# A change to a kernel

A Trainium2 kernel in raw Bass. Each change is traced through the code before it is run; then its result is given, and at the end why.

## The inputs

From the reference program:

~~~python
D_MODEL = 1024
BATCH = 1
SEQ = 512
DEPTH = 1
PLE_DIM = 256
HEAD_DIM = 64
D_CONF = 3 * D_MODEL // 8
D_SHORT = 3 * D_MODEL // 8
D_POOL = D_MODEL - D_CONF - D_SHORT
D_IN = 2 * D_CONF + 3 * D_SHORT + D_POOL
IN_SPLITS = tuple(int(v) for v in np.cumsum([D_CONF, D_CONF, D_SHORT, D_SHORT, D_SHORT]))
CONF_KERNEL = 31
SHORT_KERNEL = 3
POOL_WINDOWS = (2, 4, 8, 16)
N_POOL_GROUPS = len(POOL_WINDOWS)
POOL_GROUP = D_POOL // N_POOL_GROUPS
N_EXPERTS = 32
TOP_K = 4
D_EXPERT = D_MODEL
SWIGLU_LIMIT = 7.0
SWIGLU_ALPHA = 1.702
MOE_BLOCK = 128
LN_EPS = 1e-5
DEEPNORM_ALPHA = float((2 * DEPTH) ** 0.25)
DEEPNORM_BETA = float((8 * DEPTH) ** -0.25)
ATTN_WIDTH = D_MODEL // 2
ATTN_HEADS = 8
ATTN_HEAD_DIM = ATTN_WIDTH // ATTN_HEADS
DILATED_PAIRS = ((128, 1), (512, 4), (2048, 16))
ATTN_BLOCK = 128
ROPE_THETA = 10000.0
HGRN_WIDTH = D_MODEL - ATTN_WIDTH
HGRN_EXPAND = 128
HGRN_HEADS = HGRN_WIDTH // HGRN_EXPAND
HGRN_CHUNK = 16
NORM_EPS = 1e-6
def setup_inputs(seed=0):
    out = dict(first_inputs(seed))
    for name, value in second_inputs(seed + 1).items():
        if name != "x":
            out[name + "_2"] = value
    return out
def setup_inputs(seed=0):
    import zlib
    import numpy as np
    out = dict(_drawn_inputs(seed))
    spreads = {}
    factors = {'conv_a_b': 2.698,
     'ln_a_b': 3.908,
     'router_b': 2.71,
     'b_gate_up': 7.932,
     'b_down': 5.238,
     'norm1_w_2': 4.296,
     'hgrn_norm_w_2': 6.846,
     'norm2_w_2': 13.47,
     'final_norm_w_2': 7.444}
    for name, (base, spread) in spreads.items():
        noise = np.random.default_rng([zlib.crc32(name.encode()), seed]).standard_normal(out[name].shape)
        drawn = base * np.exp(spread * noise) if base else spread * noise
        out[name] = __import__('jax').numpy.asarray(drawn.astype(out[name].dtype))
    for name, factor in factors.items():
        out[name] = (out[name] * factor).astype(out[name].dtype)
    return out
~~~

## The kernel

This version passes the check below. Parts that the changes do not touch are left out, as marked.

~~~python
from contextlib import ExitStack
import numpy as np
import concourse.bass as bass
from concourse import mybir
ALU = mybir.AluOpType
ACT = mybir.ActivationFunctionType
AX = mybir.AxisListType
F32 = mybir.dt.float32
F32R = mybir.dt.float32r
I32 = mybir.dt.int32
U32 = mybir.dt.uint32
P = 128
S = 512
# ... lines 14 to 22 left out
E = 32
TOPK = 4
# ... lines 25 to 30 left out
CAP = 96
BLOCKS = (S * TOPK + E * (CAP - 1)) // CAP
TABLE = BLOCKS + 4
LEAST_BLOCKS = -(-S * TOPK // CAP)
MAX_PER_EXPERT = -(-S // CAP)
META = 64
NB_META = 57
META_T = META - 1
META_LAST = META - 2
CHUNKS = 2
ROUNDS = 3
GU_PIECES = 8
PIECES = 12
ORDER = [0, 1, 10, 11, 2, 3, 4, 5, 6, 7, 8, 9]
PLACE = [ORDER.index(i) for i in range(PIECES)]
# ... lines 46 to 66 left out
CH = 4096
# ... lines 68 to 83 left out
for _name, _n in (("conv_a_w", NC_T * CONV_A), ("conv_a_b", NC_T), ("ln_a_g", NC_T), ("ln_a_b", NC_T),
                  ("conv_b_w", NC_T * CONV_B), ("pool_scale", 2), ("ln1_g", KT), ("ln1_b", KT),
                  ("norm1", KT), ("norm2", KT), ("hg_norm", HG_HEADS), ("lb", 2 * HG_HEADS),
                  ("eps", 2), ("expert", 1)):
# ... lines 88 to 99 left out
    def wait(self, but=0):
        self.eng.wait_ge(self.sem, self.base + self.n - but)
def build(nc, a):
    ctx = ExitStack()
    with ctx:
# ... lines 105 to 109 left out
        with ExitStack() as alias:
            ring_r = [alias.enter_context(nc.sbuf_tensor(f"ring_r{n}", [P, w], F32R)) for n, w in enumerate(parts)]
# ... lines 112 to 124 left out
        meta = sb("meta", [1, META], I32)
        small = sb("small", [P, 128])
        bank = [ctx.enter_context(nc.psum_tensor(f"bank{i}", [P, 512], F32)) for i in range(8)]
# ... lines 128 to 131 left out
        def ring_at(at, n, of=None):
# ... lines 133 to 140 left out
        ones = cst[:, P:2 * P]
        before = cst[:, 2 * P:3 * P]
        xT = v(0, KT * S).rearrange("p (k t) -> p k t", k=KT)
        x_hi = ring_at(5 * CH, KT * S, ring_r).rearrange("p (k t) -> p k t", k=KT)
        x_lo = ring_at(4 * CH, KT * S, ring_r).rearrange("p (k t) -> p k t", k=KT)
# ... lines 146 to 158 left out
        AV, AG, CG, BV, BG, PL = [0, 2, 4], [1, 3, 5], [6, 8, 10], [7, 9, 11], [14, 15, 16], [12, 13]
# ... lines 160 to 186 left out
        bias_wide = v(12288, 4 * 512)
        bias_row = v(4096, 4 * 512)[CAP:CAP + 1, :]
# ... lines 189 to 198 left out
        raw_w = [ring_at(n * HW, HW) for n in range(PIECES)]
        w_lo = [ring_at(n * HW, HW, ring_r) for n in range(PIECES)]
# ... lines 201 to 252 left out
        on = c2[:, 2 * S:6 * S].rearrange("p (j c) -> p j c", j=TT)
# ... lines 254 to 277 left out
        names = """xT_in consts_in xtok_in start_in ln_rows_in late_in table_zeroed h_out scattered y_out z_ready z_evac
            pads_ready conv_ready sq_ready mean_ready var_ready std_ready ln_a_ready sgl_ready pool_in_ready
            pool_ready short_ready zhi_done zlo_done lgT_ready pool_out_ready mixT_ready mix_ready mix_evac v1_ready s1_ready hn_ready hT_done_a
            hT_done_v hnT_ready h_ready router_ready mask_ready pos_ready e_ready meta_ready dest_ready
            gm_ready gT_ready GT_ready bdn_parts pleg_ready plep_ready ple_parts ple_evac bdn_ready bdn_done idx_in sum_begun
            idx_kept tok_kept rows_in bias_in bias_spread seeded hi_done lo_done used gate_done
            sig_done act_ready xt_ready x_hi x_lo turned act_hi act_lo y_copied row_sel_ready sums_ready c2_in s2_ready x2_ready ss_ready
# ... lines 285 to 292 left out
        raw_in = [sem(f"raw_in{n}") for n in range(PIECES)]
# ... lines 294 to 305 left out
        def after(b, s):
            return b * PIECES + (s + 1)
# ... lines 308 to 323 left out
        def out_rows(eng, n):
            q = 2 - n
            eng.wait_ge(chunk_in[q], 16 * (PRE_SLOT.count(q) + len(range(q, HALVES, RING2)) + 1))
            return slot(q).rearrange("p (k c) -> p k c", k=KT)
        def bdn_bank(g):
            return bank[3] if g == 6 else bank[5 * (g % 2)]
        def xt_bank(b, q):
            return bank[6 + q] if isinstance(b, int) and b == 0 else bank[4 + q]
        def ffn_used(f):
            return 2 * f + 2 if f < FFN_T else 2 * FFN_T + (f - FFN_T) + 1
        block = ctx.enter_context(nc.Block())
        @block.sync
        def _(sp):
            x_rows = a["xT"].rearrange("p (k t) -> p k t", k=KT)
            sp.dma_start(xT[:, 0:2, :], x_rows[:, 0:2, :]).then_inc(s["start_in"], 16)
            sp.dma_start(slot(0)[:, 0:CH // 4], a["wd"][0, :, 0:CH // 4]).then_inc(s["start_in"], 16)
            sp.dma_start(xT[:, 2:KT, :], x_rows[:, 2:KT, :]).then_inc(s["xT_in"], 16)
            sp.dma_start(slot(0)[:, CH // 4:CH // 2], a["wd"][0, :, CH // 4:CH // 2]).then_inc(s["xT_in"], 16)
            sp.dma_start(slot(0)[:, CH // 2:CH], a["wd"][0, :, CH // 2:CH]).then_inc(chunk_in[0], 16)
            for n in range(1, PRE):
                if n == 2:
                    sp.wait_ge(s["consts_in"], 16 * 9)
                if n in pre_used:
                    sp.wait_ge(s[pre_used[n][0]], pre_used[n][1])
                sp.dma_start(slot(PRE_SLOT[n])[:, 0:chunk_cols(n)], a["wd"][n, :, 0:chunk_cols(n)])\
                  .then_inc(chunk_in[PRE_SLOT[n]], 16)
            sp.wait_ge(s["meta_ready"], 3)
            T = sp.value_load(meta[0:1, META_T:META_T + 1], min_val=LEAST_BLOCKS, max_val=BLOCKS)
# ... lines 352 to 360 stand in the diff
                    elif i == 6:
                        sp.wait_ge(s["plep_ready"], 2 * TT)
                    elif i == 7:
                        sp.wait_ge(s["bdn_ready"], 2 * TT)
                    elif i == 8:
# ... lines 366 to 371 stand in the diff
            sp.dma_start(rowvec[:, D:2 * D], a["rows"][3:4, :].broadcast_to([P, D])).then_inc(s["ln_rows_in"], 16)
            def more_loads(b):
                with sp.If(b[0] < T):
                    block_loads(b[0], False)
                    if b[1:]:
                        more_loads(b[1:])
            with sp.Fori(1, BLOCKS, ROUNDS) as b:
                more_loads([b + q for q in range(ROUNDS)])
            for n in range(HALVES):
                if n < RING2:
                    sp.wait_ge(s["used"], last * PIECES + (PLACE[2 * n + 1] + 1))
                else:
                    sp.wait_ge(s[post_used[n - RING2][0]], post_used[n - RING2][1])
                sp.dma_start(p_raw[n % RING2], a["wp"][n]).then_inc(chunk_in[n % RING2], 16)
                if n == 1:
                    sp.wait_ge(s["y_out"], last * 16)
                    for i in range(TT):
                        sp.dma_start(acc[:, i, :], sum_dram[i * P:(i + 1) * P, :]).then_inc(sum_in[i], 16)
                if n == 2:
                    sp.wait_ge(s["used"], last * PIECES + (PLACE[7] + 1))
                    sp.dma_start(token_row[0:CAP, :], a["tokens"].broadcast_to([CAP, S])).then_inc(s["late_in"], 16)
                    sp.dma_start(c2[:, S:4 * S], a["c2"]).then_inc(s["c2_in"], 16)
                    sp.dma_start(lmask, a["lmask"].rearrange("p (l s) -> p l s", l=8)).then_inc(s["c2_in"], 16)
            for n in range(2):
                sp.wait_ge(s["vt_ready"], 4 + 4 * n)
                sp.dma_start(slot(2 - n), a["wo"][n]).then_inc(chunk_in[2 - n], 16)
            for f in range(FFN_HALVES):
                if f == 0:
                    sp.wait_ge(s["vt_ready"], 8)
                elif f == 2:
                    sp.wait_ge(s["sc_done"], HEADS * TT)
                    sp.wait_ge(s["oT_ready"], TT)
                elif f >= FRAW:
# ... lines 405 to 418 left out
        def _(pool):
# ... lines 420 to 425 left out
            pool.dma_start(slot_dram.rearrange("(p n) o -> p (n o)", p=CAP).bitcast(I32), a["table0"]).then_inc(s["table_zeroed"], 16)
            pool.wait_ge(s["ln_rows_in"], 32)
            for i in range(TT):
                pool.wait_ge(s["hn_ready"], TT)
                pool.tensor_tensor(acc[:, i, :], hn[:, i, :], rowvec[:, 0:D], ALU.mult).then_inc(s["h_ready"], 1)
                pool.wait_ge(s["h_ready"], 2 * i + 1)
                pool.tensor_tensor(acc[:, i, :], acc[:, i, :], rowvec[:, D:2 * D], ALU.add).then_inc(s["h_ready"], 1)
                pool.wait_ge(s["h_ready"], 2 * i + 2)
                pool.dma_start(h_dram[i * P:(i + 1) * P, :], acc[:, i, :]).then_inc(s["h_out"], 16)
            pool.wait_ge(s["table_zeroed"], 16)
            pool.wait_ge(s["dest_ready"], 1)
            for i in range(TT):
                for k in range(TOPK):
                    c = i * TOPK + k
                    pool.indirect_dma_start(slot_dram, bass.IndirectOffsetOnAxis(ap=dest[:, c:c + 1], axis=0),
                                            pairs[:, 4 * c:4 * c + 4], None).then_inc(s["scattered"], 16)
            pool.wait_ge(s["scattered"], 16 * TT * TOPK)
            pool.dma_start(places_row, slot_dram.rearrange("(p n) o -> p (n o)", p=CAP)).then_inc(s["idx_in"], 16)
            pool.wait_ge(s["idx_in"], 16)
            pool.wait_ge(s["h_out"], 16 * TT)
            pool.wait_ge(s["meta_ready"], 3)
            T = pool.value_load(meta[0:1, META_T:META_T + 1], min_val=LEAST_BLOCKS, max_val=BLOCKS)
            def wait_counted(name, value):
                pool.wait_ge(s[name], value)
                pool.sem_inc(s["pool_waited"], 1)
            def gather(b):
                pool.tensor_copy(idx_tok[0:CAP, :], places[0:CAP, bass.ds(b, 1), 1]).then_inc(s["tok_kept"], 1)
                wait_counted("tok_kept", b + 1)
# ... lines 454 to 460 stand in the diff
                pool.partition_broadcast(bias_wide, bias_row).then_inc(s["bias_spread"], 1)
            def keep_rows(b):
                pool.tensor_copy(idx_row[0:CAP, :], places[0:CAP, bass.ds(b, 1), 0]).then_inc(s["idx_kept"], 1)
                pool.tensor_copy(gate_cur[0:CAP, :], places[0:CAP, bass.ds(b, 1), 2].bitcast(F32)).then_inc(s["idx_kept"], 1)
            def rows_out(b):
                wait_counted("y_copied", b * 2 + 2)
                wait_counted("idx_kept", b * 2 + 2)
                pool.indirect_dma_start(sum_dram, bass.IndirectOffsetOnAxis(ap=idx_row[0:CAP, :], axis=0),
                                        y_sb[0:CAP, :], None, bounds_check=S + CAP - 1, compute_op=ALU.add)\
# ... lines 470 to 481 stand in the diff
            for i in range(TT):
                if i == TT - 1:
                    pool.wait_ge(s["pleg_ready"], 2 * TT)
                    step(pool.memset(spare_cols.bitcast(F32), 0.0))
                if i == 0:
                    wait_counted("rows_in", 16)
                    spread_bias(0, True)
                pool.wait_ge(s["bdn_done"], 2 * i + 2)
                pool.dma_start(sum_dram[i * P:(i + 1) * P, :], acc[:, i, :]).then_inc(s["sum_begun"], 16)
            block_pool(0, True)
            pool.wait_ge(s["sum_begun"], 16 * TT)
            def more_pool(b):
                with pool.If(b[0] < T):
                    block_pool(b[0], False)
                    if b[1:]:
                        more_pool(b[1:])
            with pool.Fori(1, BLOCKS, ROUNDS) as b:
                more_pool([b + q for q in range(ROUNDS)])
            def head_queries(h):
                lo = (h % 2) * DH
                other = DH - lo
                if h < 2:
                    pool.wait_ge(s["rot_done"], 1 if h == 0 else 8)
                    step(pool.memset(q_only[h][other:other + DH, :], 0.0))
                else:
                    pool.wait_ge(s["sc_ready"], TT * (h - 1))
                pool.tensor_copy(q_only[h % 2][lo:lo + DH, :], qkT[lo:lo + DH, h // 2, :]).then_inc(s["q_ready"], 1)
# ... lines 509 to 511 left out
        def _(act):
# ... lines 513 to 522 left out
            def z_hi(c):
                chunk(act, c)
                act.activation(zw_hi[c], zw_raw[c], ACT.Copy).then_inc(s["zhi_done"], 1)
            act.wait_ge(s["xT_in"], 32)
            act.activation(x_hi[:, 0:KT // 2, :], xT[:, 0:KT // 2, :], ACT.Copy).then_inc(s["zhi_done"], 1)
            act.activation(x_hi[:, KT // 2:KT, :], xT[:, KT // 2:KT, :], ACT.Copy).then_inc(s["zhi_done"], 1)
            z_hi(1)
            for j in range(17):
# ... lines 531 to 534 left out
                act.activation(dst, bank[j % 4][:, :], ACT.Sigmoid if j in AG else ACT.Copy).then_inc(s["z_evac"], 1)
# ... lines 536 to 541 left out
            for rows in WO_ROWS:
                for n in range(2):
                    chunk(act, 5 + n)
                    act.activation(wo_hi[n][:, rows], wo_raw[n][:, rows], ACT.Copy).then_inc(s["zhi_done"], 1)
            def mix_hi(k):
                act.activation(mixT_hi[k], mixT[k], ACT.Copy).then_inc(s["zhi_done"], 1)
# ... lines 548 to 551 left out
            act.activation(rs_a, bank[5][:, :], ACT.Sqrt, bias=eps_ln, scale=1.0 / C_CONF).then_inc(s["std_ready"], 1)
            for i in range(2):
                act.wait_ge(s["pool_out_ready"], i + 1)
                act.activation(z[:, PL[i], :], bank[6 + i][:, :], ACT.Copy, scale=pcol("pool_scale", i))\
# ... lines 556 to 565 left out
            for i in range(TT):
                act.wait_ge(s["v1_ready"], i + 1)
                act.activation(rstd[:, i:i + 1], mva[:, i, 1:2], ACT.Sqrt, bias=eps_ln).then_inc(s["s1_ready"], 1)
# ... lines 569 to 571 left out
            for k in range(0, KT, 2):
                act.wait_ge(s["hnT_ready"], k + 1)
                act.activation(hT[:, k, :], bank[k][:, :], ACT.Identity, bias=pcol("ln1_b", k), scale=pcol("ln1_g", k))\
                   .then_inc(s["hT_done_a"], 1)
            act.wait_ge(s["router_ready"], 1)
            act.activation(lgT[0:E, :], bank[0][0:E, :], ACT.Copy).then_inc(s["lgT_ready"], 1)
            act.wait_ge(s["e_ready"], 1)
            act.activation(gate[:, :, :], gate[:, :, :], ACT.Exp).then_inc(s["e_ready"], 1)
            def split_hi(b, s_, first=False, end=None):
                landed(act, b, s_)
                if end is not None:
                    act.wait_ge(s["used"], after(end, PIECES + s_ - 4))
                elif not first or s_ >= 8:
                    act.wait_ge(s["used"], after(b, s_ - 4))
                elif s_ == 1:
                    act.wait_ge(s["plep_ready"], 2 * TT)
                    act.wait_ge(s["ple_evac"], 6)
                elif s_ == 4:
                    act.wait_ge(s["bdn_ready"], 2 * TT)
                elif s_ == 5:
                    act.wait_ge(s["ple_evac"], 2 * TT)
                elif s_ == 6:
                    act.wait_ge(s["used"], after(0, 1))
                elif s_ == 7:
                    act.wait_ge(s["used"], after(0, 4))
                act.activation(w_hi[pair(first, s_)], raw_w[ORDER[s_]], ACT.Copy)\
                   .then_inc(s["hi_done"], counted(first or end is not None, s_))
            def ple_gate(g):
                act.wait_ge(s["pleg_ready"], g + 1)
                if g >= 4:
                    act.wait_ge(s["ple_evac"], g - 3)
                act.activation(sgate[g % 4], bank[1 + g % 2][:, :], ACT.Sigmoid)
                act.wait_ge(s["plep_ready"], g + 1)
                act.activation(pproj[g % 4], bank[3 + g % 2][:, :], ACT.Copy).then_inc(s["ple_parts"], 1)
            act.wait_ge(s["h_ready"], 2 * TT)
            act.wait_ge(s["hnT_ready"], KT)
            def gathered_hi(b):
                act.wait_ge(s["xt_ready"], b + 1)
                for q in range(2):
# ... lines 611 to 620 stand in the diff
                if g == 2:
                    act.wait_ge(s["gT_ready"], 1)
                    act.activation(GT, bank[6][:, :], ACT.Copy).then_inc(s["GT_ready"], 1)
# ... lines 624 to 632 stand in the diff
                   .then_inc(s["sig_done"], 1)
            def turned_hi(b, c):
                act.wait_ge(s["turned"], b * CHUNKS + (c + 1))
# ... lines 636 to 657 stand in the diff
                for n in range(2):
                    act.activation(y_sb[0:CAP, n * 512:(n + 1) * 512], bank[6 + n][0:CAP, :], ACT.Copy,
                                   scale=gate_cur[0:CAP, :]).then_inc(s["y_copied"], 1)
            def first_chunk(b, first=False):
                sigmoids(b, 0)
                split_hi(b, 9, first)
# ... lines 664 to 670 stand in the diff
            for s_ in range(6, 9):
                split_hi(0, s_, True)
            first_chunk(0, True)
            def half_hi(h):
                half_in(act, h)
                act.activation(p_hi[h % RING2], p_raw[h % RING2], ACT.Copy).then_inc(s["fhi_done"], 1)
            def block_act(b):
# ... lines 678 to 685 stand in the diff
                seeds(b, 1)
                for s_ in range(4, 8):
                    split_hi(b, s_)
                outputs(b - 1)
                split_hi(b, 8)
                first_chunk(b)
            def rest_act(b):
                sigmoids(last, 1)
                split_hi(b, 2, end=last)
                turned_hi(last, 1)
                split_hi(b, 3, end=last)
                half_hi(0)
                half_hi(1)
                outputs(last)
            def more_act(b):
                with act.If(b[0] < T):
                    block_act(b[0])
                    if b[1:]:
                        more_act(b[1:])
            with act.Fori(1, BLOCKS + 1, ROUNDS) as b:
                with act.If(b <= T):
                    more_act([b + q for q in range(ROUNDS)])
                    with act.If(T < b + ROUNDS):
                        rest_act(T)
            def deviation(i):
                act.wait_ge(s["v1_ready"], TT + i + 1)
                act.activation(rstd[:, i:i + 1], mva[:, i, 1:2], ACT.Sqrt, bias=eps_ln).then_inc(s["s2_ready"], 1)
            def mean_square(i):
# ... lines 714 to 716 left out
                act.activation(rstd[:, 4 + i:5 + i], rstd[:, 4 + i:5 + i], ACT.Sqrt, bias=eps_rms, scale=1.0 / D)\
                   .then_inc(s["ss_ready"], 1)
            def normed(i):
                act.wait_ge(s["x2_ready"], X2_ROOT[i])
                act.activation(un[:, i, :], h2[:, i, :], ACT.Copy, scale=rstd[:, 4 + i:5 + i]).then_inc(s["un_ready"], 1)
# ... lines 722 to 731 left out
            for k in range(KT):
                act.wait_ge(s["unT_ready"], k + 1)
                act.activation(uT_hi[:, k, :], bank[k][:, :], ACT.Copy, scale=pcol("norm1", k)).then_inc(s["uT_done_a"], 1)
# ... lines 735 to 737 left out
            for j in range(20):
# ... lines 739 to 741 left out
                elif j < 8:
                    act.activation(hF[:, (j - 4) * S:(j - 3) * S], bank[j % 2][:, :], ACT.Sigmoid).then_inc(s["hsig_ready"], 1)
                elif j < 12:
                    act.activation(hG[:, j - 8, :], bank[j % 2][:, :], ACT.Sigmoid).then_inc(s["hsig_ready"], 1)
                else:
# ... lines 747 to 749 left out
                    act.activation(raw[:, m % 2, :], bank[j % 2][:, :], ACT.Copy).then_inc(s["p_evac"], 1)
# ... lines 751 to 756 left out
            def vt_out(g):
# ... lines 758 to 760 left out
                act.activation(v_tok[:, g, :] if g < 4 else i_tok[:, g - 4, :], bank[6 + g % 2][:, :], ACT.Copy)\
                   .then_inc(s["vt_evac"], 1)
            def probs_out(u):
# ... lines 764 to 767 left out
                act.activation(pTa[i], bank[2 + u % 2][:, 0:(i + 1) * P], ACT.Copy).then_inc(s["pt_evac"], 1)
            def head_out(h):
                act.wait_ge(s["pv_ready"], TT * (h + 1))
                lo = (h % 2) * DH
                act.activation(mix_att[lo:lo + DH, h // 2, :], bank[4 + h % 2][lo:lo + DH, :], ACT.Copy)\
                   .then_inc(s["pv_evac"], 1)
            def hgrn_evac(j):
# ... lines 775 to 777 left out
                act.activation(on[:, j, :], bank[6 + j % 2][:, :], ACT.Copy)
# ... lines 779 to 782 left out
            def exps(u):
# ... lines 784 to 787 left out
                act.activation(ex[i], sc[i], ACT.Exp, bias=att_s[:, i:i + 1], scale=-1.0,
                               accum_out=att_s[:, AHEAD + i:AHEAD + i + 1]).then_inc(s["e2_ready"], 1)
            def wo_part_hi(q, n):
                out_rows(act, n)
                act.activation(wo2_hi[n][q], wo2_raw[n][:, wo_rows[q]], ACT.Copy).then_inc(s["fhi_done"], 1)
            def head_pair_hi(k):
                act.wait_ge(s["pv_evac"], 2 * k + 2)
                act.activation(mixed_hi[k], mixed[k], ACT.Copy).then_inc(s["fhi_done"], 1)
# ... lines 796 to 801 left out
            for u in range(HEADS * TT):
# ... lines 803 to 818 left out
                elif u in WO_AT[2:4]:
                    head_pair_hi(WO_AT.index(u) - 2)
            act.wait_ge(s["o_evac"], TT)
            act.activation(hms, hms, ACT.Sqrt, bias=eps_rms, scale=1.0 / P).then_inc(s["ostd_ready"], 1)
# ... lines 823 to 827 left out
            for j in range(TT):
                act.wait_ge(s["hmix_ready"], j + 1)
                act.activation(hg_hi[:, :, j * P:(j + 1) * P], mix_hg[:, :, j * P:(j + 1) * P], ACT.Copy).then_inc(s["fhi_done"], 1)
            def ffn_hi(f):
# ... lines 832 to 834 left out
                elif f >= 1:
                    act.wait_ge(s["o2_ready"], 2 * TT)
                act.activation(f_hi[f % FPAIRS], fraw_w[f % FRAW], ACT.Copy).then_inc(s["fhi_done"], 1)
            def tile_hi(k):
# ... lines 839 to 841 left out
                act.activation(kt_hi[:, k % 4, :], fact[:, k, :], ACT.Copy).then_inc(s["kt_hi"], 1)
            ffn_hi(0)
            for i in range(TT):
# ... lines 845 to 847 left out
                act.activation(rstd[:, i:i + 1], rstd[:, i:i + 1], ACT.Sqrt, bias=eps_rms, scale=1.0 / D)\
                   .then_inc(s["ss_ready"], 1)
            for k in range(KT):
                act.wait_ge(s["unT_ready"], KT + k + 1)
                act.activation(u2T_hi[:, k, :], bank[k][:, :], ACT.Copy, scale=pcol("norm2", k)).then_inc(s["u2T_hi"], 1)
# ... lines 853 to 870 left out
            for i in range(TT - 1):
# ... lines 872 to 874 left out
                mean_root(i, 2 * i + 1, bias=eps_rms)
# ... lines 876 to 881 left out
            mean_root(i, 2 * i + 2, bias=rstd[:, 1:2])
        @block.tensor
        def _(pe):
# ... lines 885 to 889 left out
            def product(out, x_hi, x_lo, w_hi, w_lo, start, stop):
                pe.matmul(out, x_hi, w_hi, start=start, stop=False, skip_group_check=True)
                pe.matmul(out, x_hi, w_lo, start=False, stop=False, skip_group_check=True)
                return pe.matmul(out, x_lo, w_hi, start=False, stop=stop, skip_group_check=True)
# ... lines 894 to 908 left out
            def z_tile(j):
# ... lines 910 to 914 left out
                for k in range(KT):
                    ins = product(bank[j % 4][:, :], hi[:, k, at:at + P], lo[:, k, at:at + P], x_hi[:, k, :], x_lo[:, k, :],
# ... lines 917 to 929 left out
            accumulate(bank[4][:, :], [(ones, z[:, t, :]) for t in AV]).then_inc(s["asum_ready"], 1)
# ... lines 931 to 936 left out
            accumulate(bank[5][:, :], [(ones, z[:, t, :]) for t in AG]).then_inc(s["var_ready"], 1)
# ... lines 938 to 1004 left out
            for i in range(TT):
                accumulate(bank[5][:, i * E:(i + 1) * E],
                           [(ones, mask[:, j, :]) for j in range(i)] + [(before, mask[:, i, :])])
            accumulate(bank[5][:, TT * E:(TT + 1) * E], [(ones, mask[:, j, :]) for j in range(TT)])\
                .then_inc(s["pos_ready"], 1)
            ple(1)
            pe.wait_ge(s["gm_ready"], 2)
            for i in range(TT):
                ins = pe.transpose(bank[6][:, i * P:(i + 1) * P], gates[:, i, :, :].rearrange("p r e -> p (r e)"), ident)
            ins.then_inc(s["gT_ready"], 1)
            def gathered(b):
                pe.wait_ge(s["rows_in"], b * 16 + 16)
                for k in range(KT):
                    ins = pe.transpose(xt_bank(b, k // 4)[:, (k % 4) * CAP:(k % 4 + 1) * CAP],
                                       xg[0:CAP, k * P:(k + 1) * P], ident[0:CAP, 0:CAP])
                ins.then_inc(s["xt_ready"], 1)
            def bias_down(g):
                i, n = divmod(g, 2)
                if g >= 2:
                    pe.wait_ge(s["bdn_done"], g - 1)
                else:
                    pe.wait_ge(s["meta_ready"], 1)
                if g == 6:
                    pe.wait_ge(s["ple_parts"], 2 * TT - 1)
                pe.matmul(bdn_bank(g)[:, :], GT[:, i * P:(i + 1) * P], bdn_parts[:, n * 512:(n + 1) * 512],
                          start=True, stop=True).then_inc(s["bdn_ready"], 1)
            ple(2)
            ple(3)
            pe.wait_ge(s["GT_ready"], 3)
            pe.wait_ge(s["bdn_parts"], 2)
            for g in range(4, 2 * TT):
# ... lines 1036 to 1050 stand in the diff
                for r in range(4):
                    ins = pe.transpose(bank[4 + c][:, r * CAP:(r + 1) * CAP],
                                       act_sb[c][0:CAP, r * P:(r + 1) * P], ident[0:CAP, 0:CAP])
                ins.then_inc(s["turned"], 1)
            def gate_up(b, s_, first=False):
                i = ORDER[s_]
                c, at = divmod(i, 4)
                pe.wait_ge(s["lo_done"], after(b, s_))
                hi, lo = (w.rearrange("p (k h n) -> p k h n", k=2, h=2) for w in (w_hi[pair(first, s_)], w_lo[i]))
                for q in range(2):
                    k = 2 * at + q
                    for h in range(2):
                        ins = product(bank[2 * c + h][:, :], xT_hi[:, k, :], xT_lo[:, k, :],
                                      hi[:, q, h, :], lo[:, q, h, :], False, k == KT - 1)
                        if k == KT - 1 and h == 0:
                            ins.then_inc(s["gate_done"], 1)
                ins.then_inc(s["used"], counted(first, s_))
            def down(b, s_, edge=False):
                i = ORDER[s_]
                d = i - GU_PIECES
                pe.wait_ge(s["lo_done"], after(b, s_))
                hi, lo = (w.rearrange("p (r c) -> p r c", r=2) for w in (w_hi[s_ % PAIRS], w_lo[i]))
                for r in range(2):
                    k = 2 * d + r
                    for n in range(2):
                        ins = product(bank[6 + n][:, :], actT_hi[:, k, :], actT_lo[:, k, :],
                                      hi[:, r, n * 512:(n + 1) * 512], lo[:, r, n * 512:(n + 1) * 512],
                                      k == 0, k == KT - 1)
                ins.then_inc(s["used"], counted(edge, s_))
            def rest_of_down(b, last=False):
                pe.wait_ge(s["act_lo"], b * CHUNKS)
                down(b, 2, last)
                down(b, 3)
            def block_pe(b, first):
                pe.wait_ge(s["x_lo"], b + 1)
                if first:
                    pe.wait_ge(s["pool_steps"], 4)
                pe.wait_ge(s["seeded"], b * CHUNKS + 1)
# ... lines 1089 to 1096 left out
                if first:
                    pe.wait_ge(s["ple_parts"], 2 * TT)
                    pe.wait_ge(s["bdn_done"], 2 * TT)
                pe.wait_ge(s["seeded"], b * CHUNKS + 2)
# ... lines 1101 to 1105 left out
                pe.wait_ge(s["act_lo"], b * CHUNKS + 1)
# ... lines 1107 to 1131 left out
            def more_pe(b):
                with pe.If(b[0] < T):
# ... lines 1134 to 1136 left out
            with pe.Fori(1, BLOCKS + 1, ROUNDS) as b:
                with pe.If(b <= T):
                    more_pe([b + q for q in range(ROUNDS)])
                    with pe.If(T < b + ROUNDS):
                        sum_begun(0)
                        turn(last, 1)
                        rest_of_down(T, True)
                        token_sums(T)
# ... lines 1145 to 1151 left out
            def p_tile(j):
# ... lines 1153 to 1156 left out
                elif 6 <= j < 10:
                    pe.wait_ge(s["hsig_ready"], j - 1)
                elif 10 <= j < 14:
                    pe.wait_ge(s["p_evac_v"], j - 5)
                elif j >= 14:
# ... lines 1162 to 1169 left out
            def level(n):
# ... lines 1171 to 1175 left out
                for h in range(HG_HEADS):
# ... lines 1177 to 1182 left out
                    elif n == TILE_LEVELS + 1:
# ... lines 1184 to 1254 left out
            def w_out(g, first, last):
                i, n = divmod(g, 2)
                w = out_rows(pe, n)
                for k in range(first, last):
# ... lines 1259 to 1266 left out
                if last == KT:
# ... lines 1268 to 1291 left out
            for g in range(2, 5):
                if g == 2:
                    pe.wait_ge(s["pt_evac"], HEADS * TT)
                elif g == 4:
# ... lines 1296 to 1357 left out
        def _(dve):
# ... lines 1359 to 1362 left out
            for q in range(2):
                half = slice(q * KT // 2, (q + 1) * KT // 2)
                dve.wait_ge(s["zhi_done"], q + 1)
                dve.tensor_tensor(x_lo[:, half, :], xT[:, half, :], x_hi[:, half, :].bitcast(F32), ALU.subtract)\
# ... lines 1367 to 1503 left out
            step(dve.tensor_tensor_scan(end, ones[:, 0:E], nblk, 0.0, ALU.mult, ALU.add))
# ... lines 1505 to 1523 left out
            dve.tensor_copy(meta[0:1, 0:NB_META], metaf[0:1, 0:NB_META]).then_inc(s["meta_ready"], 1)
            step(dve.tensor_scalar(metaf[0:1, META_LAST:META_LAST + 1], end[0:1, E - 1:E], -1.0, None, ALU.add))
            dve.tensor_copy(meta[0:1, META_LAST:META_LAST + 1], metaf[0:1, META_LAST:META_LAST + 1])\
               .then_inc(s["meta_ready"], 1)
            dve.tensor_copy(meta[0:1, META_T:META], end[0:1, E - 1:E]).then_inc(s["meta_ready"], 1)
# ... lines 1529 to 1533 left out
                rows = slice(r * E, (r + 1) * E)
                dve.tensor_tensor(GT[rows, :], bank[6][rows, :], GT[rows, :].bitcast(F32), ALU.subtract).then_inc(s["GT_ready"], 1)
            def split_lo(b, s_, edge=False, first=False):
                i = ORDER[s_]
                dve.wait_ge(s["hi_done"], after(b, s_))
                dve.tensor_tensor(w_lo[i], raw_w[i], w_hi[pair(first, s_)].bitcast(F32), ALU.subtract)\
                   .then_inc(s["lo_done"], counted(edge, s_))
            dve.wait_ge(s["h_out"], 16 * TT)
            def gathered_lo(b):
                dve.wait_ge(s["x_hi"], b + 1)
                for q in range(2):
                    ins = dve.tensor_tensor(xT_lo[:, 4 * q:4 * q + 4, 0:CAP],
                                            xt_bank(b, q)[:, 0:4 * CAP].rearrange("p (k s) -> p k s", k=4),
                                            xT_hi[:, 4 * q:4 * q + 4, 0:CAP].bitcast(F32), ALU.subtract)
                ins.then_inc(s["x_lo"], 1)
            def gated(g):
                i, n = divmod(g, 2)
                part = acc[:, i, n * 512:(n + 1) * 512]
                dve.wait_ge(s["ple_parts"], g + 1)
                dve.tensor_tensor(plet, sgate[g % 4], pproj[g % 4], ALU.mult).then_inc(s["ple_evac"], 1)
                dve.wait_ge(s["ple_evac"], g + 1)
                dve.wait_ge(s["h_ready"], 2 * i + 2)
                step(dve.scalar_tensor_tensor(part, part, ALPHA, plet, ALU.mult, ALU.add))
            def biased(g):
                part = acc[:, g // 2, g % 2 * 512:(g % 2 + 1) * 512]
                dve.wait_ge(s["bdn_ready"], g + 1)
                dve.tensor_tensor(part, part, bdn_bank(g)[:, :], ALU.add).then_inc(s["bdn_done"], 1)
            for g in range(4):
# ... lines 1562 to 1576 stand in the diff
                                  bank[4 + c][:, 0:4 * CAP].rearrange("p (k s) -> p k s", k=4),
                                  actT_hi[:, 4 * c:4 * c + 4, 0:CAP].bitcast(F32), ALU.subtract)\
                   .then_inc(s["act_lo"], 1)
            def activations(b, c):
                own = Steps(dve, s["moe_dve"], b * (2 * CHUNKS) + 2 * c)
                up, sig = up_sb[0:CAP, :], sig_sb[0:CAP, :]
                dve.wait_ge(s["used"], after(b, 5 + 4 * c))
                own.mark(dve.tensor_scalar(up, bank[2 * c + 1][0:CAP, :], 1.0 - LIMIT, 1.0 + LIMIT, ALU.max, ALU.min))
                dve.wait_ge(s["sig_done"], b * CHUNKS + (c + 1))
                own(dve.tensor_tensor(sig, bank[2 * c][0:CAP, :], sig, ALU.mult))
                dve.scalar_tensor_tensor(act_sb[c][0:CAP, :], sig, TOP_GATE, up, ALU.min, ALU.mult)\
                   .then_inc(s["act_ready"], 1)
            def first_chunk(b, first=False):
                activations(b, 0)
                split_lo(b, 9, first, first)
                split_lo(b, 10, first, first)
                turned_lo(b, 0)
                split_lo(b, 11, first, first)
            split_lo(0, 1, True, True)
            for s_ in range(4, 9):
                split_lo(0, s_, True, True)
            first_chunk(0, True)
            def block_dve(b):
                split_lo(b, 0)
                gathered_lo(b)
                activations(b - 1, 1)
                split_lo(b, 1)
                split_lo(b, 2)
# ... lines 1605 to 1608 left out
            def rest_dve(b):
                activations(last, 1)
                split_lo(b, 2, True)
                turned_lo(last, 1)
                split_lo(b, 3)
            def more_dve(b):
                with dve.If(b[0] < T):
# ... lines 1616 to 1618 left out
            with dve.Fori(1, BLOCKS + 1, ROUNDS) as b:
                with dve.If(b <= T):
                    more_dve([b + q for q in range(ROUNDS)])
                    with dve.If(T < b + ROUNDS):
                        rest_dve(T)
# ... lines 1624 to 1656 left out
            dve.wait_ge(s["idx_kept"], T * 2)
# ... lines 1658 to 1665 left out
            second_norm(1)
            combine(2)
            first_root(1).then_inc(s["x2_ready"], 1)
            combine(3)
            second_norm(2)
            second_norm(3)
            first_rms(2)
            first_rms(3)
            for k in range(KT):
                dve.wait_ge(s["uT_done_a"], k + 1)
                dve.scalar_tensor_tensor(uT_lo[k], bank[k][:, :], pcol("norm1", k), uT_hi[:, k, :].bitcast(F32),
                                         ALU.mult, ALU.subtract).then_inc(s["uT_done_v"], 1)
            half_lo(2)
            H4 = HG_HEADS
            l0, l1 = par[:, PAR["lb"]:PAR["lb"] + H4], par[:, PAR["lb"] + H4:PAR["lb"] + 2 * H4]
            e0, e1, top, lb, lb1 = (small[:, n * H4:(n + 1) * H4] for n in range(5))
            step(dve.tensor_tensor(top, l0, l1, ALU.max))
            step(dve.tensor_tensor(e0, l0, top, ALU.subtract))
            dve.tensor_tensor(e1, l1, top, ALU.subtract).then_inc(s["lb_ready"], 1)
            dve.wait_ge(s["lb_ready"], 2)
            step(dve.tensor_tensor(top, e0, e1, ALU.add))
            step(dve.reciprocal(top, top))
            step(dve.tensor_tensor(lb, e0, top, ALU.mult))
            step(dve.tensor_tensor(lb1, e1, top, ALU.mult))
            for j in range(4):
                part = hQ[:, j * S:(j + 1) * S]
                dve.wait_ge(s["hsig_ready"], j + 1)
                dve.tensor_tensor(part, part, bank[j % 2][:, :], ALU.mult).then_inc(s["p_evac_v"], 1)
# ... lines 1694 to 1699 stand in the diff
                step(dve.tensor_scalar(part, part, lb1[:, j:j + 1], lb[:, j:j + 1], ALU.mult, ALU.add))
                ins = dve.tensor_scalar(hK[:, j * S:(j + 1) * S], part, -1.0, 1.0, ALU.mult, ALU.add)
                if j == 3:
                    ins.then_inc(s["fK_ready"], 1)
                if j % 2 == 0:
                    half_lo(4 + j // 2)
            def rotate(m):
                dve.wait_ge(s["p_evac"], m + 1)
                if m == 0:
                    dve.wait_ge(s["c2_in"], 32)
                step.mark(dve.tensor_tensor(qkT[:, m, :], raw[:, m % 2, :], cosT, ALU.mult))
                dve.wait_ge(swap_in[m % 2], 64 * (m // 2 + 1))
                step(dve.tensor_tensor(swp[:, m % 2, :], swp[:, m % 2, :], sinT, ALU.mult))
                dve.tensor_tensor(qkT[:, m, :], qkT[:, m, :], swp[:, m % 2, :], ALU.add).then_inc(s["rot_done"], 1)
            for n in range(LEVELS + 1):
                dve.wait_ge(s["lv_ready"], n + 1)
                if n == 0:
                    dve.wait_ge(s["fK_ready"], 1)
                    dve.tensor_tensor(hQ, hQ, hF, ALU.mult).then_inc(s["lv_upd"], 1)
                    dve.wait_ge(s["c2_in"], 32)
                elif n < LEVELS:
                    L = 1 << (n - 1)
                    qv = hQ.rearrange("p (n a l) -> p n a l", a=2, l=L)
                    kv = hK.rearrange("p (n a l) -> p n a l", a=2, l=L)
                    tv = tot[n - 1].rearrange("p (n a) -> p n a", a=2)
                    N = HG_HEADS * S // (2 * L)
                    dve.wait_ge(s["lv_upd"], n)
                    step.mark(dve.tensor_tensor(tot[n], tv[:, :, 0], tv[:, :, 1], ALU.mult))
# ... lines 1728 to 1732 left out
                for h in range(HG_HEADS):
# ... lines 1734 to 1738 left out
                    elif n == TILE_LEVELS + 1:
# ... lines 1740 to 1781 left out
            for u in range(HEADS * TT):
# ... lines 1783 to 1790 left out
                elif u - 1 in WO_AT[2:4]:
# ... lines 1792 to 1874 left out
def constants():
# ... lines 1876 to 1878 left out
    c["cst"] = np.concatenate([np.eye(P), np.ones((P, P)), p[:, None] < p[None, :]], axis=1).astype(f)
    t = np.arange(S)
    windows = np.repeat([[2, 4], [8, 16]], P // 2, axis=1).reshape(2, P)
    c["invcnt"] = (1.0 / np.minimum(t[None, None, :] + 1, windows.T[:, :, None])).astype(f).reshape(P, 2 * S)
# ... lines 1883 to 1889 left out
    c["expert"] = np.where(p < 2 * E, p % E, -1).astype(f)[:, None]
# ... lines 1891 to 1906 left out
def kernel(**inputs):
# ... lines 1908 to 1931 left out
    gu = x["w_gate_up"][0].reshape(E, 4, 2, P, 2, CHUNKS, 512)
# ... lines 1933 to 1945 left out
    arrays["par"] = np.concatenate(
        [per_channel(x["conv_a_w"][0]), per_channel(x["conv_a_b"]), per_channel(x["ln_a_g"]), per_channel(x["ln_a_b"]),
# ... lines 1948 to 1950 left out
         np.tile(np.array([[LN_EPS, NORM_EPS]], np.float32), (P, 1)), c.pop("expert")], axis=1)
# ... lines 1952 to 1962 left out
    bgu = np.zeros((P, 4 * 512), np.float32)
    bgu[0:E] = bgu[E:2 * E] = x["b_gate_up"][0].reshape(E, 2, CHUNKS, 512).transpose(0, 2, 1, 3).reshape(E, -1)
    arrays["bgu"] = bgu
# ... lines 1966 to 1976 left out
~~~

## The check

Each version is built for the chip and then run in the instruction-level simulator with its race detector on. The run must end, and the outputs must be finite and agree with the reference within bounds. A version can fail by a data race, a semaphore race, a deadlock, NaN or inf, wrong values, a read of memory that it has not written, or a refusal by the build. The simulator fills memory that was never written with NaN and refuses most reads of bytes that still belong to an earlier tile.

## Change 1, to the kernel above

~~~diff
--- before.py
+++ after.py
@@ -352,9 +352,8 @@
             last = sp.value_load(meta[0:1, META_LAST:META_LAST + 1], min_val=LEAST_BLOCKS - 1, max_val=BLOCKS - 1)
             def block_loads(b, first):
                 expert = sp.value_load(meta[0:1, bass.ts(b, 1)], min_val=0, max_val=E - 1)
-                if not first:
-                    sp.wait_ge(s["bias_spread"], b)
-                sp.dma_start(bias_row, a["bgu"][bass.ts(expert, 1), :]).then_inc(s["bias_in"], 16)
+                if first:
+                    sp.dma_start(bias_row, a["bgu"][bass.ts(expert, 1), :]).then_inc(s["bias_in"], 16)
                 for i in range(PIECES):
                     if not first:
                         sp.wait_ge(s["used"], after(b, PLACE[i]) if i >= 10 else after(b - 1, PLACE[i]))
@@ -366,6 +365,9 @@
                         sp.wait_ge(s["pleg_ready"], 2 * TT)
                     sp.dma_start(raw_w[i], a["wmoe"][bass.ts(expert, 1), i].rearrange("o p n -> (o p) n"))\
                       .then_inc(raw_in[i], 16)
+                following = sp.value_load(meta[0:1, bass.ds(b + 1, 1)], min_val=0, max_val=E - 1)
+                sp.wait_ge(s["bias_spread"], b + 1)
+                sp.dma_start(bias_row, a["bgu"][bass.ts(following, 1), :]).then_inc(s["bias_in"], 16)
             block_loads(0, True)
             sp.wait_ge(s["h_ready"], 2 * TT)
             sp.dma_start(rowvec[:, 0:D], a["rows"][2:3, :].broadcast_to([P, D])).then_inc(s["ln_rows_in"], 16)
@@ -454,7 +456,7 @@
                 pool.indirect_dma_start(xg[0:CAP, :], None, h_dram,
                                         bass.IndirectOffsetOnAxis(ap=idx_tok[0:CAP, :], axis=0))\
                     .then_inc(s["rows_in"], 16)
-            def spread_bias(b, first):
+            def spread_bias(b, first=False):
                 wait_counted("bias_in", b * 16 + 16)
                 if not first:
                     wait_counted("seeded", b * CHUNKS)
@@ -470,12 +472,12 @@
                     .then_inc(s["y_out"], 16)
             def block_pool(b, first):
                 wait_counted("rows_in", b * 16 + 16)
-                if not first:
-                    spread_bias(b, first)
                 wait_counted("xt_ready", b + 1)
                 gather(b + 1)
                 if not first:
                     rows_out(b - 1)
+                spread_bias(b + 1)
+                if not first:
                     wait_counted("y_out", b * 16)
                 keep_rows(b)
             gather(0)
@@ -611,10 +613,30 @@
                     ins = act.activation(xT_hi[:, 4 * q:4 * q + 4, 0:CAP],
                                          xt_bank(b, q)[:, 0:4 * CAP].rearrange("p (k s) -> p k s", k=4), ACT.Copy)
                 ins.then_inc(s["x_hi"], 1)
+            def seeds(b, c, first=False):
+                if c == 0:
+                    act.wait_ge(s["bias_spread"], b + 1)
+                    if first:
+                        act.wait_ge(s["bdn_done"], 5)
+                    else:
+                        act.wait_ge(s["act_ready"], b * CHUNKS - 1)
+                elif first:
+                    act.wait_ge(s["bdn_done"], 7)
+                else:
+                    act.wait_ge(s["act_ready"], b * CHUNKS)
+                for h in range(2):
+                    q = 2 * c + h
+                    ins = act.activation(bank[q][:, :], bias_wide[:, q * 512:(q + 1) * 512], ACT.Identity if h else ACT.Copy,
+                                         **(dict(bias=ones[:, 0:1]) if h else {}))
+                ins.then_inc(s["seeded"], 1)
             for g in range(2 * TT):
                 if g == 2 * TT - 1:
+                    act.wait_ge(s["meta_ready"], 3)
+                    T = act.value_load(meta[0:1, META_T:META_T + 1], min_val=LEAST_BLOCKS, max_val=BLOCKS)
+                    last = act.value_load(meta[0:1, META_LAST:META_LAST + 1], min_val=LEAST_BLOCKS - 1, max_val=BLOCKS - 1)
                     act.wait_ge(s["pleg_ready"], 2 * TT)
                     gathered_hi(0)
+                    seeds(0, 0, True)
                 ple_gate(g)
                 if g == 2 * TT - 2:
                     split_hi(0, 0, True)
@@ -624,9 +646,6 @@
                 if g == 0:
                     act.wait_ge(s["late_in"], 32)
                     act.activation(bdn_parts, bdn, ACT.Copy).then_inc(s["bdn_parts"], 1)
-            act.wait_ge(s["meta_ready"], 3)
-            T = act.value_load(meta[0:1, META_T:META_T + 1], min_val=LEAST_BLOCKS, max_val=BLOCKS)
-            last = act.value_load(meta[0:1, META_LAST:META_LAST + 1], min_val=LEAST_BLOCKS - 1, max_val=BLOCKS - 1)
             def sigmoids(b, c):
                 act.wait_ge(s["gate_done"], b * CHUNKS + (c + 1))
                 act.activation(sig_sb[0:CAP, :], bank[2 * c][0:CAP, :], ACT.Sigmoid, scale=SW_ALPHA)\
@@ -636,22 +655,6 @@
                 act.activation(actT_hi[:, 4 * c:4 * c + 4, 0:CAP],
                                bank[4 + c][:, 0:4 * CAP].rearrange("p (k s) -> p k s", k=4), ACT.Copy)\
                    .then_inc(s["act_hi"], 1)
-            def seeds(b, c, first=False):
-                if c == 0:
-                    act.wait_ge(s["bias_spread"], b + 1)
-                    if first:
-                        act.wait_ge(s["bdn_done"], 5)
-                    else:
-                        act.wait_ge(s["x_lo"], b + 1)
-                elif first:
-                    act.wait_ge(s["bdn_done"], 7)
-                else:
-                    act.wait_ge(s["act_ready"], b * CHUNKS)
-                for h in range(2):
-                    q = 2 * c + h
-                    ins = act.activation(bank[q][:, :], bias_wide[:, q * 512:(q + 1) * 512], ACT.Identity if h else ACT.Copy,
-                                         **(dict(bias=ones[:, 0:1]) if h else {}))
-                ins.then_inc(s["seeded"], 1)
             def outputs(b):
                 act.wait_ge(s["used"], after(b + 1, 3))
                 act.wait_ge(s["idx_kept"], b * 2 + 2)
@@ -664,7 +667,6 @@
                 split_hi(b, 10, first)
                 turned_hi(b, 0)
                 split_hi(b, 11, first)
-            seeds(0, 0, True)
             for s_ in (1, 4, 5):
                 split_hi(0, s_, True)
             seeds(0, 1, True)
@@ -678,8 +680,8 @@
                 split_hi(b, 0)
                 sigmoids(b - 1, 1)
                 gathered_hi(b)
+                seeds(b, 0)
                 split_hi(b, 1)
-                seeds(b, 0)
                 split_hi(b, 2)
                 turned_hi(b - 1, 1)
                 split_hi(b, 3)
@@ -1036,15 +1038,15 @@
                 if g < 2 * TT - 1:
                     ple(g)
                 else:
+                    pe.wait_ge(s["meta_ready"], 3)
+                    T = pe.value_load(meta[0:1, META_T:META_T + 1], min_val=LEAST_BLOCKS, max_val=BLOCKS)
+                    last = pe.value_load(meta[0:1, META_LAST:META_LAST + 1], min_val=LEAST_BLOCKS - 1, max_val=BLOCKS - 1)
                     ple_gate(g)
                     ple_proj(g)
                 if g == 2 * TT - 2:
                     gathered(0)
                 bias_down(2 * g - 8)
                 bias_down(2 * g - 7)
-            pe.wait_ge(s["meta_ready"], 3)
-            T = pe.value_load(meta[0:1, META_T:META_T + 1], min_val=LEAST_BLOCKS, max_val=BLOCKS)
-            last = pe.value_load(meta[0:1, META_LAST:META_LAST + 1], min_val=LEAST_BLOCKS - 1, max_val=BLOCKS - 1)
             pe.wait_ge(s["ple_parts"], 2 * TT - 1)
             def turn(b, c):
                 pe.wait_ge(s["act_ready"], b * CHUNKS + (c + 1))
@@ -1562,15 +1564,15 @@
                 gated(g)
             for g in range(4, 2 * TT):
                 if g == 2 * TT - 1:
+                    dve.wait_ge(s["meta_ready"], 3)
+                    T = dve.value_load(meta[0:1, META_T:META_T + 1], min_val=LEAST_BLOCKS, max_val=BLOCKS)
+                    last = dve.value_load(meta[0:1, META_LAST:META_LAST + 1], min_val=LEAST_BLOCKS - 1, max_val=BLOCKS - 1)
                     gathered_lo(0)
                 gated(g)
                 if g == 2 * TT - 2:
                     split_lo(0, 0, True, True)
                 biased(2 * g - 8)
                 biased(2 * g - 7)
-            dve.wait_ge(s["meta_ready"], 3)
-            T = dve.value_load(meta[0:1, META_T:META_T + 1], min_val=LEAST_BLOCKS, max_val=BLOCKS)
-            last = dve.value_load(meta[0:1, META_LAST:META_LAST + 1], min_val=LEAST_BLOCKS - 1, max_val=BLOCKS - 1)
             def turned_lo(b, c):
                 dve.wait_ge(s["act_hi"], b * CHUNKS + (c + 1))
                 dve.tensor_tensor(actT_lo[:, 4 * c:4 * c + 4, 0:CAP],
@@ -1694,6 +1696,7 @@
                 if j == 2:
                     half_lo(3)
             step.mark(dve.memset(AT, 0.0))
+            dve.wait_ge(s["bias_spread"], T + 1)
             for j in range(4):
                 part = hF[:, j * S:(j + 1) * S]
                 dve.wait_ge(s["hsig_ready"], 5 + j)
~~~

### Trace

1. Hunks in order.
- SP `block_loads`: `bias_row` is loaded at entry only for block 0; each block ends by loading the row of block b+1 (`meta`, `bias_row`, `bias_in`, `bias_spread`).
- Pool `spread_bias`: default argument.
- Pool `block_pool`: spreads b+1, after `rows_out(b - 1)`, block 0 included (`bias_wide`, `bias_in`, `seeded`).
- ACT: `seeds` and the `T`/`last` loads move up; `seeds(0, 0, True)` precedes `ple_gate(7)`; the wait `x_lo` b+1 becomes `act_ready` 2b-1 (banks 0, 1).
- ACT: old loads, old `seeds` and old call removed; `seeds(b, 0)` precedes `split_hi(b, 1)`.
- PE and DVE: `T`/`last` loads move inside g == 7.
- DVE: wait `bias_spread` T+1 before the `hF`/`hK` loop.

2. `bias_in` counts. SP issues row 0 at entry of block 0, row 1 at its end, row b+1 at the end of block b. `spread_bias(0, True)` waits 16; `block_pool(0)` calls `spread_bias(1)`, waiting 32; block 5 waits 112, which is rows 0 to 6. The last block T-1 waits (T+1)*16, and SP has issued exactly T+1 rows. Each new row DMA waits `bias_spread` b+1, so spread b has finished reading `bias_row`, and Pool had already passed the wait for that row. No two DMAs on `bias_in` are in flight together. Counts agree.

3. Overwriting `bias_wide`. `spread_bias(b + 1)` waits `seeded` (b+1)*2, so both seeds of block b have read it: 2 for b=0, 12 for b=5, 2T for T-1. `seeds(b, 0)` waits `bias_spread` b+1, i.e. spreads 0 to b. Spread b+1 cannot come before `seeds(b, 1)`. Closed by `wait_counted("seeded", b * CHUNKS)`.

4. Can the first block deadlock? ACT at g=7 waits `bdn_done` 5 before `ple_gate(7)`. On DVE, `biased(4)` stands at g=6 after `gated(6)`, needing `ple_parts` 7, and `split_lo(0, 0)`, needing `split_hi(0, 0)`. ACT issues both at g=6. PE issues `bias_down(4)` at g=6, needing only `bdn_done` 3. DVE then does `gathered_lo(0)`, whose `x_hi` 1 comes before `seeds` on ACT. The wait `bias_spread` 1 needs Pool at i=0, before its `bdn_done` waits, and needs row 0, SP's first DMA of the block. No step there needs `ple_gate(7)`. PE may issue `bias_down(6)`: `ple_parts` 7 has been met. No cycle.

5. Pool in block 0: `spread_bias(1)` waits `seeded` 2 and `bias_in` 32. `seeds(0, 1)` waits `bdn_done` 7, after `split_hi` of 1, 4 and 5, whose printed waits are PLE and bias-down counts. SP's piece loads wait on `plep_ready`, `bdn_ready`, `pleg_ready` among the printed ones. None needs the delayed `keep_rows(0)`; `outputs(0)` needs it, in ACT block 1. PE's `pool_steps` memset is issued earlier, at i=3. No cycle.

6. Middle block, b=5. Pool waits `bias_in` 112: SP must finish `block_loads(5)`, whose pieces 10 and 11 wait `used` after(5, 2) and after(5, 3), the down slots that finish block 4. PE reaches these after `act_lo` 10, supplied by `turned_hi(4, 1)` on ACT and DVE's chunk 1. ACT gets there after `seeds(5, 0)`, which waits `bias_spread` 6; spread 5 was issued by `block_pool(4)` after `rows_out(3)`, which needs `outputs(3)` in ACT block 4. All that is earlier. `outputs(4)` waits `idx_kept` 10, which is `keep_rows(4)` in `block_pool(4)`. The chain runs backwards in blocks only. The last trip has the same shape; SP waits `bias_spread` T, given by `block_pool(T-2)`.

7. Is `act_ready` 2b-1 enough for banks 0 and 1? `activations(b-1, 0)` gives increment (b-1)*2+1 = 2b-1. Its two bank reads are `bank[1]` (clamp) and `bank[0]` (sigmoid product), and it waits `used` after(b-1, 5), the last chunk-0 gate piece, so PE is finished with those banks too. The last operation reads the product; `own(...)` orders the earlier ones in the passing form. For b=1 the wait is 1, for b=5 it is 9. DVE may still read banks 2 and 3 for chunk 1, or 4 and 5 in `gathered_lo(b)`: different banks. The Trainium skill's PSUM page places collisions at bank and quadrant, so none arises. PE's `gate_up(b)` waits `seeded` 2b+1.

8. First-block banks: bank 0 last serves `bias_down(4)`, read by `biased(4)`; `bdn_bank(6)` is bank 3, odd g use bank 5. Bank 1 last serves gate g=6, read by ACT earlier; g=7 uses bank 2. The wait `pleg_ready` 8 also precedes. The seeds are accumulated onto: the PSUM page says ScalarE writes leave `has_written` alone. `bias_down(4)` covered all 512 columns of bank 0, and its set bits remain; bank 1's sigmoid source likewise spans 512 columns. Same condition as before, since no TensorE write to these banks falls between the two positions.

9. Does dropping `x_lo` expose `xT_hi`? ACT next rewrites it in `gathered_hi(b+1)`, after PE's `xt_ready` b+2. `turned_hi(b-1, 1)` needs `turned`, and PE's `block_pe` begins with `x_lo` b+1. The visible protection remains; PE's middle lines are left out.

10. Meta beyond T: `following` reads `meta[b+1]`, at most index 53, within the 57 copied columns, so it is written. Could its value for block T be 32 against `max_val=E - 1`? The formula is left out. Host `bgu` has 128 rows, and row 32 repeats row 0, so the bytes at least exist and are finite; the spread is never seeded. Open risk, not a shown fault.

11. The extra spread T writes `bias_wide` late. Its later occupants are left out, but the DVE wait T+1 stands before the `hK` writes. On Pool, `keep_rows(T-1)` follows the spread, and DVE waits `idx_kept` 2T before the combines. The GPSIMD page says each core starts the next instruction after its own share, and completion takes all eight cores, so that count also follows the spread's completion. If ACT's `hF` writes share the bytes, they come after the norms and hence after that wait. SP's late loads have no printed wait on spread T; their addresses are not printed. `token_row[0:CAP]` leaves out partition 96 of `bias_row`.

12. `pool_waited` gains two increments in block 0 (`bias_in`, `seeded`); later blocks keep eight. No consumer of it is printed, so an absolute count cannot be checked.

13. The moved `value_load`s follow `meta_ready` 3, signalled by DVE before its own g loops; all uses of `T` and `last` come later.

14. Weighing: no certain fault appears. The riskiest new access is the surplus spread T into `bias_wide`, closed for DVE by `dve.wait_ge(s["bias_spread"], T + 1)` and for chained work by `idx_kept` 2T. Remaining doubts are the value past T, the `pool_waited` users and an alias with SP's late loads. The forecast is a pass.

Verdict before the run: it passes the check (chance of passing: 69 in 100).

### Result

The version failed with a data race.

~~~text
RaceCondition: Serialization hazard (Pool instruction with Q7 core 6 reading SBUF partitions 96-111 then Pool instruction with Q7 core 0 reading SBUF partitions 96-111): the earlier instruction completes at semaphore $157 >= 32 and engine Pool has only waited for $157 >= 16 when the current instruction issues; two Q7 cores both reading, or both writing, the same 16 SBUF partitions at the same time can corrupt data and hang the Pool engine (seen on trn2 hardware). Make the Pool engine wait for the earlier instruction's completion before it issues the current one.
Earlier instruction:
I-858 :  PL DMACopy out=[dt.float32@room_set+4096:[[24576, 96], [1, 1024]]] in=[dt.float32@h_rows_set:[[1024, 512], [1, 1024]], dt.uint32@idx_tok_set:[[1, 96], [1, 1]], R[Pool_last_index_856]] queue=qPoolDynamic mode=Copy oob_is_err=True cce_op=AluOpType.bypass single_packet=False ant_dge_precooked=False  update:S[rows_in]+=16
Current instruction:
I-863 :  PL PartitionBroadcast out=[dt.float32@room_set+12288:[[24576, 128], [1, 2048]]] in=[dt.float32@room_set+2363392:[[24576, 1], [1, 2048]]] isa_opcode=240 verify=True op_name=PartitionBroadcast _channels=128  update:S[bias_spread]++1
~~~

## Trying a fix

I-858 is the indirect gather into `xg` in `gather(1)`. It raises `rows_in` to 32, while Pool has waited only for 16. I-863 is the broadcast of `spread_bias(1)`, whose core 0 reads partitions 96-111, where `bias_row` stands; the message gives the gather's core 6 the same partitions. The change placed `spread_bias(b + 1)` behind `gather(b + 1)` and set this off. The same slip follows `rows_out(b - 1)`: its `y_out` wait now stands behind the spread. The repair here lets Pool's DMAs complete before the broadcast. Moving the `rows_in` wait down, with b * 16 + 32, keeps the `pool_waited` total, because the entry wait is then already covered. `sum_begun` moves up too, as a precaution for the plain copies.

~~~diff
--- before.py
+++ after.py
@@ -472,12 +472,11 @@
                     .then_inc(s["y_out"], 16)
             def block_pool(b, first):
-                wait_counted("rows_in", b * 16 + 16)
                 wait_counted("xt_ready", b + 1)
                 gather(b + 1)
                 if not first:
                     rows_out(b - 1)
+                    wait_counted("y_out", b * 16)
+                wait_counted("rows_in", b * 16 + 32)
                 spread_bias(b + 1)
-                if not first:
-                    wait_counted("y_out", b * 16)
                 keep_rows(b)
             gather(0)
@@ -491,6 +490,6 @@
                 pool.wait_ge(s["bdn_done"], 2 * i + 2)
                 pool.dma_start(sum_dram[i * P:(i + 1) * P, :], acc[:, i, :]).then_inc(s["sum_begun"], 16)
+            pool.wait_ge(s["sum_begun"], 16 * TT)
             block_pool(0, True)
-            pool.wait_ge(s["sum_begun"], 16 * TT)
             def more_pool(b):
                 with pool.If(b[0] < T):
~~~

Before `spread_bias(1)` Pool now waits for `rows_in` 32, and in block b for `y_out` 16b as well, so neither gather nor scatter is in flight at the broadcast. These DMAs are already issued and need nothing later, so no cycle arises. The next gather follows `tok_kept`, whose copy core 0 starts after its share of the broadcast. Doubts remain over any left-out users of `pool_waited`, over `bias_wide` aliases after the surplus spread, and over the index past T. A pass is somewhat more likely than not. Chance of passing: 64 in 100.

The patched version passed the check.

The reported fault is the open gather, and the `rows_in` wait of b * 16 + 32 before the broadcast removes it; the pass bears this out. The patched version was not run on a chip. The broadcast of row b+1 still runs a block ahead, but no longer overlaps either DMA. The moved `y_out` wait and the earlier `sum_begun` wait were not tested alone, and no message called for the latter, which may be more order than needed. Keeping the `pool_waited` total does not show that any left-out users are safe.

## Why change 1 failed

The rule comes from the message: two Q7 cores may not both read, or both write, the same 16 partitions at the same time. Sharing no bytes does not help. Before the change, `spread_bias(b, first)` stood after `rows_in` b*16+16 and before `gather(b + 1)`, and `y_out` had been waited at the end of the previous block, so neither a gather nor a scatter was open. The gather's index operand covers only 96 partitions, so why core 6 is charged is not shown. The hazard is real on trn2, so a chip is exposed too.

The trace in hindsight. Steps 2, 3, 5 and 6 followed counts, buffer reuse and cycles, but none set `spread_bias(b + 1)` beside its new Pool neighbour, the DMA of `gather(b + 1)`. The line `bias_row = v(4096, 4 * 512)[CAP:CAP + 1, :]` with `CAP = 96` shows the shifted start.

Step 11 even named partition 96 and cited per-core progress, yet used both only for aliasing and for `idx_kept`. Step 14 therefore ranked the wrong access as the riskiest.

A second pair was also missed: from b = 1, `rows_out(b - 1)` preceded the spread with no `y_out` wait between. That is likely the same hazard; no run showed it alone, and the patched version closes it. The counts of steps 2 and 12 recount correctly.

To carry over. When a Pool instruction is moved behind another that Pool has not waited for, work out which Q7 core reads and which writes each group of 16 partitions; in a compute instruction the cores are counted from the operand's start partition. Where two different cores would both read, or both write, one group, Pool must first know the earlier instruction complete, as by a wait for its full count, even where the two share no bytes.
